# Transformer block: windowed and differential attention, then gated convolutional feed-forward layer

A Trainium2 kernel in Tile, and a series of changes to it. Each change is traced through the code, then its result is given.

The kernel runs one transformer block on 512 tokens of width 1024. Most fp32 matmul operands are split into a high half by a ScalarE copy and a low half by a VectorE subtraction, and TensorE sums three products of the halves. The feed-forward up projection walks 11 column groups J; each group multiplies seven block products (p1, m5, m6, p2, m7, p3, p4) with `mul_slot`, folds them with `behind`, and applies convolution taps and Gelu. Weight halves rotate through `WB` slots of the tags whi and wlo, while other large buffers hand one slot from tile to tile under a shared tag. Between a `man.enter_context` whose `manual_schedule` lists the four compute engines and its `man.close()` these engines keep the order of the code, and the framework adds the semaphores for each read and write.

## The inputs

The reference program's inputs, by name, type and shape:

~~~text
x: float32 [1, 512, 1024]
c: float32 [1, 1024]
w_ada: float32 [1, 1024, 6144]
b_ada: float32 [1, 6144]
norm1_g: float32 [1, 1024]
w_in: float32 [1, 1024, 4352]
swa_sinks: float32 [1, 8]
diff_lambda: float32 [1, 4, 64]
diff_subln_g: float32 [1, 128]
w_branch_swa: float32 [1, 512, 1024]
w_branch_diff: float32 [1, 512, 1024]
w_out: float32 [1, 1024, 1024]
norm2_g: float32 [1, 1024]
w_up: float32 [1, 1024, 5632]
conv_w: float32 [1, 3, 2816]
conv_b: float32 [1, 2816]
w_down: float32 [1, 2816, 1024]
final_g: float32 [1024]
~~~

## The kernel

This version passes the check below. Parts that the changes do not touch are left out, as marked.

~~~python
from contextlib import ExitStack
import concourse.bass as bass
import concourse.tile as tile
from concourse import mybir
from concourse.masks import make_identity
from concourse._compat import with_exitstack
F32 = mybir.dt.float32
F32R = mybir.dt.float32r
AF = mybir.ActivationFunctionType
ALU = mybir.AluOpType
PSUM = bass.MemoryType.PSUM
P = 128
D = 1024
S = 512
KT = D // P
NT = S // P
DFF = 2816
FT = DFF // P
EPS = 1e-6
NEG = -1e30
LAM_INIT = 0.2
SWA_PAIRS = 4
DIFF_HEADS = 4
WB = 4
HP = 100000
ST = 6
ADA_EVERY = 7
ADA_EASY = 20
ADA_START = 16
G1_AT = 12
STAT_LAG = 10
NORM_LAG = 16
SWA_FILL = (0, 3, 6, 2, 2, 2, 2, 3)
DIFF_FILL = (3, 2, 4, 2)
NCOL = 161
TILE_QA, TILE_QD, TILE_KD, TILE_GA, TILE_GD = -2, 2, 6, 10, 18
# ... lines 37 to 56 left out
):
# ... lines 58 to 60 left out
    def pool(name, bufs=1, space=None, stack=ctx):
        kw = {} if space is None else {"space": space}
        return stack.enter_context(tc.tile_pool(name=name, bufs=bufs, reuse_waits="tile", **kw))
# ... lines 64 to 67 left out
    def bank(tag, bufs, shape, name, dt=F32):
        return ps.tile(shape, dt, tag=tag, bufs=bufs, name=name)
    def fbank(name):
        return bank("f", 2, [P, S], name)
    def sbank(name, shape=(P, S)):
        return bank("s", 3, list(shape), name)
    def tbank(name, shape=(P, S)):
        return bank("t", 2, list(shape), name)
    def vbank(name):
        return bank("v", 1, [P, S], name)
    def raw_tile(shape, name):
        return wp.tile(shape, F32, tag="raw", bufs=4, name=name)
    def split_pair(raw, shape, name):
        hi = wp.tile(shape, F32R, tag="whi", bufs=WB, name=name + "_h")
        lo = wp.tile(shape, F32R, tag="wlo", bufs=WB, name=name + "_l")
        split(hi, lo, raw)
        return hi, lo
    def split(hi, lo, src):
        nc.scalar.copy(hi, src)
        nc.vector.tensor_sub(lo, src, hi.bitcast(F32))
    def mm3(o, lh, ll, rh, rl, start, stop):
        nc.tensor.matmul(o, lh, rh, start=start, stop=False)
        nc.tensor.matmul(o, lh, rl, start=False, stop=False)
        nc.tensor.matmul(o, ll, rh, start=False, stop=stop)
    def mm3_rows(groups):
        for a, b, start, stop in ((0, 0, True, False), (0, 1, False, False), (1, 0, False, True)):
            for o, lhs, rhs in groups:
                nc.tensor.matmul(o, lhs[a], rhs[b], start=start, stop=stop)
    ident = cpool.tile([P, P], F32, name="ident")
    make_identity(nc, ident)
    ones = cpool.tile([P, P], F32, name="ones")
    nc.gpsimd.memset(ones, 1.0)
    warm = cpool.tile([P, 1], F32, name="warm")
    nc.vector.memset(warm, 0.0)
    nc.scalar.activation(warm, warm, AF.Exp)
    mhalf = cpool.tile([P, 4], F32, name="mhalf")
    nc.gpsimd.memset(mhalf, -0.5)
    cols = cpool.tile([P, NCOL], F32, name="cols")
    nc.scalar.dma_start(cols, columns)
# ... lines 107 to 109 left out
    sink = cpool.tile([P, 8], F32, name="sink")
    lamv = cpool.tile([P, 4, 64], F32, name="lamv")
    def rstd_start(ssq, n, d, wpool, plus=None):
        ms = wpool.tile([P, n], F32, tag="rs_a", bufs=3, name="ms")
        if plus is None:
            nc.vector.tensor_scalar(ms, ssq, 1.0 / d, EPS, ALU.mult, ALU.add)
        else:
            nc.vector.scalar_tensor_tensor(ms, ssq, 1.0 / d, plus, ALU.mult, ALU.add)
        r0 = wpool.tile([P, n], F32, tag="rs_c", bufs=3, name="r0")
        nc.gpsimd.tensor_tensor(r0, ms, mhalf[:, :n], ALU.pow)
        return ms, r0
    def rstd_end(dst, ms, r0, n, wpool):
        t = wpool.tile([P, n], F32, tag="rs_b", bufs=3, name="rt")
        if n == 1:
            nc.vector.scalar_tensor_tensor(t, r0, r0, ms, ALU.mult, ALU.mult)
        else:
            nc.vector.tensor_mul(t, r0, r0)
            nc.vector.tensor_mul(t, t, ms)
        nc.vector.scalar_tensor_tensor(dst, t, -3.0, r0, ALU.add, ALU.mult)
    def root_start(ssq, d, wpool, plus):
        r0 = wpool.tile([P, 1], F32, tag="rs_c", bufs=3, name="r0")
        nc.scalar.activation(r0, ssq, AF.Sqrt, bias=plus, scale=1.0 / d)
        ms = wpool.tile([P, 1], F32, tag="rs_a", bufs=3, name="ms")
        nc.vector.scalar_tensor_tensor(ms, ssq, 1.0 / d, plus, ALU.mult, ALU.add)
        return ms, r0
    def root_end(dst, ms, r0, wpool):
        nc.vector.reciprocal(r0, r0)
        rstd_end(dst, ms, r0, 1, wpool)
    def root_table(behind):
        nc.scalar.activation(warm, behind, AF.Sqrt, scale=0.0)
    def rstd_m2(dst, ssq, n, d, wpool, plus=None):
        rstd_end(dst, *rstd_start(ssq, n, d, wpool, plus), n, wpool)
    def parts_of(n):
        a = big.tile([P, 6, S], F32R, tag=f"h{n}A", name=f"hT{n}A")
        b = big.tile([P, 2, S], F32R, tag=f"h{n}B", name=f"hT{n}B")
        return [a[:, k] for k in range(6)] + [b[:, k] for k in range(2)]
# ... lines 146 to 148 left out
    xT = big.tile([P, KT // 2, 2 * S], F32, tag="qa", name="xT")
    adaw, w0, wts = {}, {}, {}
    def load_ada(k):
        if k % 4 < 2:
            adaw[k] = big.tile([P, 2, D], F32, tag=("outh", "outl")[k % 4], name=f"adaw{k}")
        else:
            adaw[k] = pp.tile([P, 2, D], F32, tag="adaw", bufs=2, name=f"adaw{k}")
# ... lines 156 to 158 left out
    def load_w0(k):
        w0[k] = raw_tile([P, D], f"w0_{k}")
        nc.sync.dma_start(w0[k], w_first[k])
    def x_of(k):
        return xT[:, k // 2, k % 2 * S : k % 2 * S + S]
# ... lines 164 to 175 left out
    FEATURES = {0: 0, 5: 1, 1: 2, 2: 3}
    TOKENS = {3: 0, 4: 1, 6: 2, 7: 3}
    man = ExitStack()
    man.enter_context(tc.manual_schedule(engines={nc.vector.engine, nc.scalar.engine, nc.tensor.engine, nc.gpsimd.engine}))
    def keep_warm(n):
        for i in range(n):
            nc.tensor.matmul(acc[5][:, :P], ones, ones, start=True, stop=True)
    keep_warm(10)
    cs = cpool.tile([P, 8], F32, name="cs")
# ... lines 185 to 188 left out
    csb = big.tile([P, D], F32, tag="row", name="csb")
# ... lines 190 to 197 left out
    cb = cpool.tile([P, 8], F32, name="cb")
    nc.vector.tensor_mul(cb, bsc1, n1g)
    nc.vector.tensor_copy(csb[:, :S], acc[0])
    mods = {k: pp.tile([P, 16], F32, tag="mod", bufs=3, name=f"mod{k}") for k in range(KT)}
    def mod_rows(k, j):
        a = adaw[k][:, j]
        nc.vector.tensor_tensor_reduce(a, a, csb, 1.0, 0.0, ALU.mult, ALU.add, mods[k][:, 2 + j : 3 + j])
    def mod_end(k, sums):
        m = mods[k]
        nc.scalar.activation(m[:, 0:1], sums[0], AF.Identity, bias=cb[:, k : k + 1], scale=n1g[:, k : k + 1])
        nc.scalar.activation(m[:, 1:2], sums[1], AF.Identity, bias=bsh[:, k : k + 1])
    def split_hi(k):
        pl, nb = (wp, WB) if k % 2 == 0 else (pp, 2)
        wts[k] = [pl.tile([P, D], F32R, tag=g, bufs=nb, name=f"{g}0{k}") for g in ("whi", "wlo")]
        nc.scalar.copy(wts[k][0], w0[k])
    def split_lo(k):
        nc.vector.tensor_sub(wts[k][1], w0[k], wts[k][0].bitcast(F32))
    NB = P
# ... lines 216 to 229 left out
    sqs = [pp.tile([P, 2 * S], F32, tag="sq", bufs=4, name=f"sq{p}") for p in range(KT // 2)]
# ... lines 231 to 239 left out
    rst = pp.tile([P, NT], F32, name="rst")
# ... lines 241 to 245 left out
    rstb = pp.tile([P, S], F32, name="rstb")
    hfs, tiles = {}, {}
    ALL = slice(0, S)
    def scale_x(k, sl=ALL):
        nc.vector.tensor_mul(x_of(k)[:, sl], x_of(k)[:, sl], (rstb if k else acc[7])[:, sl])
    def h_tile(k, which, sl=ALL):
        if k not in hfs:
            hfs[k] = pp.tile([P, S], F32, tag="hf", bufs=2, name=f"hf{k}")
        dst = (hTh[k], hfs[k])[which]
        tiles[k] = nc.scalar.activation(dst[:, sl], x_of(k)[:, sl], AF.Identity, bias=mods[k][:, 1:2], scale=mods[k][:, 0:1])
    def h_low(k):
        tiles[k, 0] = nc.vector.tensor_sub(hTl[k], hfs[k], hTh[k].bitcast(F32))
# ... lines 258 to 302 left out
    qsc = cpool.tile([P, 4], F32, name="qsc")
# ... lines 304 to 306 left out
    dsw = cpool.tile([P, 256], F32, name="dsw")
# ... lines 308 to 310 left out
    ddf = cpool.tile([P, 512], F32, name="ddf")
    nc.gpsimd.iota(ddf, [[1, 512]], base=-384, channel_multiplier=-1, allow_small_or_imprecise_dtypes=True)
    nc.gpsimd.affine_select(ddf, ddf, [[-1, 512]], ALU.is_ge, NEG, base=384, channel_multiplier=1)
    va = big.tile([P, NT, P], F32, tag="kvB", name="va")
# ... lines 315 to 318 left out
    qa = big.tile([P, 4, 2, S], F32R, tag="qa", name="qa")
    ka = big.tile([P, 2, S], F32R, tag="kvA", name="ka")
    outa = [big.tile([P, 4, S], F32R, tag=f"out{g}", name=f"outa{g}") for g in "hl"]
    def evac(hi, lo, src, scale=None):
        if scale is None:
            nc.scalar.copy(hi, src)
# ... lines 325 to 328 left out
    def evac_q(i):
        evac(qa[:, i, 0], qa[:, i, 1], acc6[i], qsc[:, i : i + 1])
    evac(ka[:, 0], ka[:, 1], acc[0])
    evac(qa[:, 0, 0], qa[:, 0, 1], acc[1], qsc[:, 0:1])
    vv = [big.tile([P, DIFF_HEADS, S], F32R, tag=f"vv{g}", name=f"vv{g}") for g in "hl"]
    vaT = big.tile([P, S], F32, tag="sq2", name="vaT")
    def keep_v(i):
        t = TOKENS[i] * P
        evac(*(v[:, :, t : t + P] for v in vv), acc[i].rearrange("p (h d) -> p h d", d=P))
# ... lines 338 to 343 left out
    def turn_va():
        pv = tbank("pva")
        for t in range(NT):
            nc.tensor.transpose(pv[:, t * P : (t + 1) * P], vaT[:, t * P : (t + 1) * P], ident)
        nc.scalar.copy(va.rearrange("p t d -> p (t d)"), pv)
    with tc.issue_after(tiles[KT - 1, 0].ins):
        nsink = cpool.tile([P, 8], F32, name="nsink")
        nc.vector.tensor_scalar_mul(nsink, sink, -1.0)
    def load_tile(n, name):
        r = raw_tile([P, KT, P], name)
        nc.sync.dma_start(r, w_tiles[n])
        return split_pair(r, [P, KT, P], name)
# ... lines 356 to 359 left out
    def prefetch(most=2):
        while units and len(loaded) < most:
            load, run = units.pop(0)
            loaded.append((load(), run))
# ... lines 364 to 387 left out
    def after(n, fn):
        later.append([n, fn])
    def steps(o, wts, rhs, nk, k0=0, cl=slice(0, P)):
        wh, wl = wts
        for k in range(nk):
            mm3(o, wh[:, k, cl], wl[:, k, cl], rhs[0][k0 + k], rhs[1][k0 + k], k == 0, k == nk - 1)
            if k < nk - 1:
                yield
# ... lines 396 to 398 left out
    def swa_scores(i, n0):
        if n0 == 0:
            c = pairs[i] = Pair()
            c.mx, c.nm, c.lsum, c.es = (
                ap.tile([P, 2, NT], F32, tag=t, bufs=2, name=f"{t}{i}") for t in ("mx", "nm", "lsum", "es")
            )
            c.sb = [ap.tile([P, 2, P], F32, tag="st0", bufs=2, name=f"st{i}_0")]
            c.sb += [ap.tile([P, 2, 256], F32, tag="st", bufs=ST, name=f"st{i}_{n}") for n in range(1, NT)]
# ... lines 407 to 448 left out
    def swa_transpose(i, j):
        c = pairs[i]
        pt = ap.tile([P, 1024], F32, tag=("aTh", "aTl")[j], bufs=2, name=f"pT{i}_{j}")
# ... lines 452 to 474 left out
        def q(wts):
            o = fbank(f"pqa{i}")
            yield from steps(o, wts, hT, KT)
            evac(qa[:, i, 0], qa[:, i, 1], o, qsc[:, i : i + 1])
        units.append((lambda: load_tile(TILE_QA + i, f"wqa{i}"), q))
    def add_head(h):
        def q(wts):
            t = heads[h] = ap.tile([P, 4, S], F32R, tag="qk", bufs=2, name=f"qk{h}")
            o = fbank(f"pq{h}")
            yield from steps(o, wts, hT, KT)
            evac(t[:, 0], t[:, 1], o, 2.0 ** (2 * h - 1))
        def k(wts):
            t = heads[h]
            o = fbank(f"pk{h}")
            yield from steps(o, wts, hT, KT)
            evac(t[:, 2], t[:, 3], o)
        for run, n in ((q, TILE_QD), (k, TILE_KD)):
            units.append((lambda n=n: load_tile(n + h, f"w{n}_{h}"), run))
    AW = 384
    def diff_scores(*ss):
# ... lines 495 to 511 left out
        for s, sps, w in ops:
            h, n = divmod(s, NT)
            mx = ap.tile([P, 2], F32, tag="dmx", bufs=3, name=f"dmx{h}_{n}")
            pm = []
            for m in range(2):
                st = ap.tile([P, w], F32, tag="st", bufs=ST, name=f"sd{h}_{n}_{m}")
# ... lines 518 to 523 left out
    def diff_softmax(s):
        with tc.high_priority(offset=HP):
# ... lines 526 to 528 left out
            lsum = ap.tile([P, 2], F32, tag="dls", bufs=3, name=f"dls{h}_{n}")
# ... lines 530 to 539 left out
    def diff_transpose(s):
        h, n = divmod(s, NT)
        if n == 0:
            aTs[h] = [ap.tile([P, 1664], F32R, tag=g, bufs=2, name=f"{g}{h}") for g in ("aTh", "aTl")]
# ... lines 544 to 549 left out
    def diff_values(h):
# ... lines 551 to 559 left out
        sq = big.tile([P, S], F32, tag="sq2", name=f"sq{h}")
        of = big.tile([P, S], F32, tag=("kvA", "kvB")[h % 2], name=f"of{h}")
        nc.scalar.activation(sq, o, AF.Square)
        nc.scalar.activation(of, o, AF.Copy, scale=sublnc)
        def stats():
# ... lines 565 to 567 left out
            rs = ap.tile([P, NT], F32, tag="drs", bufs=2, name=f"drs{h}")
# ... lines 569 to 577 left out
    late_mod = cpool.tile([P, 32], F32, name="late_mod")
# ... lines 579 to 587 left out
        def gate(wts):
            o = fbank(f"pga{j}")
            yield from steps(o, wts, hT, KT)
            nc.scalar.activation(ta[:, j], o, AF.Tanh, scale=0.5)
# ... lines 592 to 601 left out
        def branch(wts):
            o = fbank(f"pA{j}")
            rhs = [[outa[b][:, k] for k in range(4)] for b in range(2)]
            yield from steps(o, wts, rhs, 4, cl=slice(j % 2 * P, j % 2 * P + P))
            nc.vector.scalar_tensor_tensor(ta[:, j], ta[:, j], 1.0, o, ALU.add, ALU.mult)
# ... lines 607 to 621 left out
    with tc.issue_after(pairs[0].last.ins):
        swa_softmax(0)
        lp = cpool.tile([P, 2, 64], F32, name="lp")
        ls = cpool.tile([P, 2], F32, name="ls")
        nlam = cpool.tile([P, 1], F32, name="nlam")
# ... lines 627 to 652 left out
    ta = big.tile([P, KT, S], F32, tag="qa", name="ta")
# ... lines 654 to 688 left out
    def gpart(i, shape, name, dt=F32):
        if i < 2:
            return big.tile(shape, dt, tag=("vvh", "vvl")[i], name=name)
        return bp.tile(shape, dt, tag=f"gT{i}", name=name)
    mg = [[bp.tile([P, 2, S], F32R, tag="gx", bufs=5, name=f"mg{i}{b}") for b in "hl"] for i in range(2)]
    mg += [[bp.tile([P, 2, S], F32R, tag="gx", bufs=5, name="mg2h"), bp.tile([P, 2, S], F32R, tag="y", name="mg2l")]]
    mg += [[bp.tile([P, 2, S], F32R, tag="fgb", name="mg3h"), gpart(5, [P, 2, S], "mg3l", F32R)]]
# ... lines 696 to 701 left out
    nc.vector.tensor_scalar_mul(g1c, g1c, 0.5)
    def spread_half(dst, src, name, hf):
        pr = tbank(f"{name}{hf}")
        for k in range(4):
            nc.tensor.transpose(pr[:, k * P : (k + 1) * P], src[:, 4 * hf + k : 4 * hf + k + 1].to_broadcast([P, P]), ident)
        nc.scalar.copy(dst[:, hf * S : (hf + 1) * S], pr)
    def spread_rows(dst, src, name):
        for hf in range(2):
            spread_half(dst, src, name, hf)
    after(G1_AT, lambda: spread_rows(g1b, g1c, "pg1"))
    def add_gate_d(j):
        def gate(wts):
            o = fbank(f"pgd{j}")
            yield from steps(o, wts, hT, KT)
            tds[j] = tdall[:, j % 3]
            nc.scalar.activation(tds[j], o, AF.Tanh, scale=0.5)
# ... lines 718 to 749 left out
    man.close()
    def brow(dst, src):
        nc.gpsimd.dma_start(dst, src.partition_broadcast(P))
    TAIL = 3
# ... lines 754 to 757 left out
    g2row = big.tile([P, D], F32, tag="row", name="g2row")
    spread_rows(g2row, g2c, "pg2")
    g2b = [g2row[:, hf * S : (hf + 1) * S] for hf in range(2)]
    x1 = big.tile([P, NT, D], F32, tag="qa", name="x1")
    for t in range(NT):
        nc.sync.dma_start(x1[:, t], xd[t * P : (t + 1) * P, :])
    def eight(name):
        return [
            [tbank(name + "0"), tbank(name + "1")],
            [fbank(name + "2"), fbank(name + "3")],
            [sbank(name + "4"), sbank(name + "5")],
            [sbank(name + "6"), vbank(name + "7")],
        ]
    def load_rows(src, k, name, gate):
        r = raw_tile([P, D], name)
        nc.sync.dma_start(r, src[k * P : (k + 1) * P, :])
        nc.vector.tensor_mul(r, r, gate)
        return split_pair(r, [P, D], name)
# ... lines 776 to 797 left out
    bh = big.tile([P, 3, 4, 256], F32R, tag="hhA", name="bh")
    bl = big.tile([P, 3, 4, 256], F32R, tag="hlA", name="bl")
# ... lines 800 to 802 left out
    def add_and_stat(acc, dst, x, wpool, name):
        ss = []
        for hf in range(2):
            sl = slice(hf * S, (hf + 1) * S)
            nc.vector.tensor_add(dst[:, sl], x[:, sl], acc[hf])
            sq = wpool.tile([P, S], F32, tag="sq2", bufs=1, name=f"sq{name}{hf}")
            s1 = wpool.tile([P, 1], F32, tag="ss2", bufs=8, name=f"ss{name}{hf}")
# ... lines 810 to 813 left out
        rs = wpool.tile([P, 1], F32, tag="rs2", bufs=4, name=f"rs{name}")
        rstd_m2(rs, ss[1], 1, D, wpool, plus=ss[0])
        return rs
    NPR, H = FT // 2, S // 2
    upw = wup.rearrange("(h a p) n -> p h a n", h=2, a=4)
    def upblock(J, m, h):
        c0 = m * DFF + 2 * J * P
        return upw[:, h, :, c0 : c0 + 2 * P]
    early_w = [
        big.tile([P, 2, 4, 256], F32R, tag=g, name=f"early{i}") for i, g in enumerate(("kvA", "kvB", "outh", "outl"))
    ]
    W, R = {}, {}
    def load_raw(dst, blocks):
        nc.sync.dma_start(dst, upblock(*blocks[0]))
        for blk in blocks[1:]:
            nc.gpsimd.dma_start(dst, upblock(*blk), accum_op=ALU.add)
        return dst
    def gx4(name):
        return bp.tile([P, 4, 256], F32, tag="gx", bufs=5, name=name)
    def load_a(J, h):
        R[J, "a1%d" % (h + 1)] = load_raw(raw_tile([P, 4, 256], f"wa{J}_{h}"), [(J, 0, h)])
    def load_s1(J):
        R[J, "s1"] = load_raw(gx4(f"s1_{J}"), [(J, 1, 0), (J, 1, 1)])
    def load_s3(J):
        R[J, "s3"] = load_raw(gx4(f"s3_{J}"), [(J, 1, 0), (J, 0, 0)])
    def load_a22(J):
        R[J, "a22"] = load_raw(gx4(f"a22_{J}"), [(J, 1, 1)])
    SRC = dict(p1="a11", m5="s1", m6="s1", p2="a12", m7="s3", p3="s1", p4="a22")
    def sum_w(J, name):
        src = R[J, SRC[name]]
        nc.vector.tensor_add(src, src, R[J, "a11" if name == "m6" else "a12"])
    def cast_w(J, name):
        W[J, name] = [
            wp.tile([P, 4, 256], F32R, tag=g, bufs=WB, name=f"{name}_{J}_{g}") for g in ("whi", "wlo")
        ]
        nc.scalar.copy(W[J, name][0], R[J, SRC[name]])
    def low_w(J, name):
        hi, lo = W[J, name]
        nc.vector.tensor_sub(lo, R[J, SRC[name]], hi.bitcast(F32))
    def prep(J, name, dst=None):
        if dst is not None:
            split(dst[0], dst[1], R[J, SRC[name]])
            W[J, name] = dst
            return
        if name in ("m6", "p3"):
            sum_w(J, name)
        cast_w(J, name)
        low_w(J, name)
    load_a(0, 0)
    load_a(0, 1)
# ... lines 864 to 866 left out
    t1n = st[:, 1]
    R[0, "s1"] = load_raw(st[:, 0], [(0, 1, 0), (0, 1, 1)])
    for i, name in enumerate(("p1", "p2")):
        prep(0, name, (early_w[i][:, 0], early_w[i][:, 1]))
        W[1, name] = early_w[2 + i][:, 0], early_w[2 + i][:, 1]
    tt = [
        big.tile([P, 2, 4, 256], F32R, tag=g, name=f"t{i + 1}") for i, g in enumerate(("kvA", "kvB", "outh", "outl"))
    ]
    b11, b21 = (big.tile([P, 4, 256], F32, tag=f"h{g}B", name=f"braw{n}") for g, n in (("h", "11"), ("l", "21")))
# ... lines 876 to 879 left out
    T = dict(
        p1=(bh[:, 0], bl[:, 0]), p2=(bh[:, 1], bl[:, 1]), p3=(bh[:, 2], bl[:, 2]),
        m5=(tt[0][:, 0], tt[0][:, 1]), m6=(tt[1][:, 0], tt[1][:, 1]), m7=(tt[2][:, 0], tt[2][:, 1]),
        p4=(tt[3][:, 0], tt[3][:, 1]),
    )
    def psum(J, name):
        if name in ("m5", "p3"):
            b, h = bV, J % 2
        elif name == "p2":
# ... lines 889 to 892 left out
    av = {}
    def mul_slot(J, name, us=(0, 1)):
        o = psum(J, name)
        wh, wl = W[J, name]
        bh_, bl_ = T[name]
        for u in us:
            cu = slice(u * P, (u + 1) * P)
            for k in range(4):
                for x, (w, b) in enumerate(((wh, bh_), (wh, bl_), (wl, bh_))):
                    nc.tensor.matmul(
                        o[u], w[:, k, cu], b[:, k], start=name in ("p1", "m5", "p2") and k == 0 and x == 0,
                        stop=k == 3 and x == 2, skip_group_check=True,
                    )
    def conv_bias(J, u):
        j = 2 * J + u
        nc.scalar.activation(grow(j), av[J][:, u], AF.Identity, bias=cv[:, 66 + j : 67 + j], scale=cv[:, 44 + j : 45 + j])
    def conv_taps(J, u):
        j, a, cc = 2 * J + u, av[J][:, u], grow(2 * J + u)
        nc.vector.scalar_tensor_tensor(cc[:, 1:], a[:, : S - 1], cv[:, 22 + j : 23 + j], cc[:, 1:], ALU.mult, ALU.add)
        nc.vector.scalar_tensor_tensor(cc[:, 2:], a[:, : S - 2], cv[:, j : j + 1], cc[:, 2:], ALU.mult, ALU.add)
    def conv_gelu(J, u):
        nc.scalar.activation(grow(2 * J + u), grow(2 * J + u), AF.Gelu)
    def conv(J, u):
        conv_bias(J, u)
        conv_taps(J, u)
        conv_gelu(J, u)
    def behind(J, name):
        o = [] if name == "c22" else psum(J, name)
        g2 = g22[:, J % 2] if name in ("m5", "m7", "c22") else None
        if name == "p1":
            av[J] = big.tile([P, 2, S], F32, tag=("hhB", "hlB")[J % 2], name=f"a{J}")
        a = av[J]
        lo, hi = slice(0, H), slice(H, S)
        for u in range(2):
            cc = grow(2 * J + u)
            if name == "p1":
                nc.scalar.copy(a[:, u, lo], o[u])
            elif name == "m5":
                nc.scalar.copy(g2[:, u], o[u])
            elif name == "m6":
                nc.scalar.copy(a[:, u, hi], o[u])
            elif name == "p2":
                nc.vector.tensor_add(a[:, u, lo], a[:, u, lo], o[u])
            elif name == "m7":
                nc.vector.scalar_tensor_tensor(g2[:, u], g2[:, u], -1.0, o[u], ALU.mult, ALU.subtract)
            elif name == "p3":
                nc.vector.tensor_add(a[:, u, hi], a[:, u, hi], o[u])
            elif name == "p4":
                nc.vector.scalar_tensor_tensor(cc[:, lo], o[u], -1.0, cc[:, lo], ALU.mult, ALU.mult)
            elif name == "c22":
                nc.vector.tensor_mul(cc[:, hi], cc[:, hi], g2[:, u])
        if name == "p4":
            nc.vector.tensor_sub(grow(2 * J)[:, hi], grow(2 * J + 1)[:, hi], grow(2 * J)[:, hi])
    def out_step(t, k, hfs=(0, 1)):
        wh, wl = wo[k]
        a, b = (m[k][:, t * P : (t + 1) * P] for m in (mgh, mgl))
        for hf in hfs:
            sl = slice(hf * S, (hf + 1) * S)
            nc.tensor.matmul(oacc[t][hf], a, wh[:, sl], start=k == 0, stop=False)
            nc.tensor.matmul(oacc[t][hf], a, wl[:, sl], start=False, stop=False)
        for hf in hfs:
            sl = slice(hf * S, (hf + 1) * S)
            nc.tensor.matmul(oacc[t][hf], b, wh[:, sl], start=False, stop=k == KT - 1)
    ssq, r2, xns = {}, {}, {}
    def add_x(t, hf):
        sl = slice(hf * S, (hf + 1) * S)
        nc.vector.tensor_add(x1[:, t, sl], x1[:, t, sl], oacc[t][hf])
    def square2(t, hfs=(0, 1)):
        for hf in hfs:
            sq = big.tile([P, S], F32, tag="sq2", name=f"sqo{t}{hf}")
            ssq[t, hf] = bp.tile([P, 1], F32, tag="ss2", bufs=8, name=f"sso{t}{hf}")
            nc.scalar.activation(sq, x1[:, t, hf * S : (hf + 1) * S], AF.Square, accum_out=ssq[t, hf])
            if hf == 0:
                nc.vector.tensor_scalar(ssq[t, 0], ssq[t, 0], 1.0 / D, EPS, ALU.mult, ALU.add)
    def norm_a(t):
        r2[t] = root_start(ssq[t, 1], D, bp, ssq[t, 0])
    def norm_b(t):
        rs = bp.tile([P, 1], F32, tag="rs2", bufs=4, name=f"rso{t}")
        root_end(rs, *r2[t], bp)
        xns[t] = xnp[t // 2][:, t % 2]
        return rs
    def norm_c(t, rs):
        nc.vector.tensor_scalar_mul(xns[t], x1[:, t], rs)
    def norm_halves(t, rs):
        nc.vector.tensor_scalar_mul(xns[t][:, :S], x1[:, t, :S], rs)
        nc.scalar.activation(xns[t][:, S:], x1[:, t, S:], AF.Copy, scale=rs)
    def turn2(t, g):
        tp = tbank(f"th{t}_{g}", (P, 2, 256))
        for kk in range(2):
            for u in range(2):
                nc.tensor.transpose(
                    tp[:, kk, u * P : (u + 1) * P], xns[t + u][:, (2 * g + kk) * P : (2 * g + kk + 1) * P], ident
                )
        return tp
    def mod_one(dst, tp, g, kk, on_vector=False):
        k = 2 * g + kk
        if on_vector:
            nc.vector.tensor_scalar(dst[:, kk], tp[:, kk], a2c[:, k : k + 1], s2c[:, k : k + 1], ALU.mult, ALU.add)
        else:
            nc.scalar.activation(dst[:, kk], tp[:, kk], AF.Identity, bias=s2c[:, k : k + 1], scale=a2c[:, k : k + 1])
    def ks(g):
        return slice(2 * (g % 2), 2 * (g % 2) + 2)
    def early(g, part):
        src = (b11, b21)[g // 2][:, ks(g)]
        hi, lo = bh[:, g // 2, ks(g)], bl[:, g // 2, ks(g)]
        if part == "act":
            mod_one(src, tps[g], g, 0)
        elif part == "vec":
            mod_one(src, tps[g], g, 1, True)
        elif part == "hi":
            nc.scalar.copy(hi, src)
        else:
            nc.vector.tensor_sub(lo, src, hi.bitcast(F32))
    def hi_t(i, src, q=slice(0, 4)):
        nc.scalar.copy(tt[i][:, 0, q], src[:, q])
    def lo_t(i, src, q=slice(0, 4)):
        nc.vector.tensor_sub(tt[i][:, 1, q], src[:, q], tt[i][:, 0, q].bitcast(F32))
    for k in range(KT - TAIL):
# ... lines 1011 to 1013 left out
    man = ExitStack()
    man.enter_context(tc.manual_schedule(engines={nc.vector.engine, nc.scalar.engine, nc.tensor.engine, nc.gpsimd.engine}))
    V, q0, q1 = nc.vector, ks(0), ks(1)
    def hi_early(i):
        nc.scalar.copy(W[1, f"p{i}"][0], R[1, f"a1{i}"])
    def lo_early(i, q):
        hi, lo = W[1, f"p{i}"]
        V.tensor_sub(lo[:, q], R[1, f"a1{i}"][:, q], hi[:, q].bitcast(F32))
    hi_early(1)
    lo_early(1, slice(0, 4))
    cast_w(0, "m5")
    low_w(0, "m5")
    hi_early(2)
    for k in last:
        out_step(0, k)
    add_x(0, 0)
    add_x(0, 1)
    square2(0)
    lo_early(2, q0)
    norm_a(0)
    lo_early(2, q1)
    norm_c(0, norm_b(0))
    for k in last:
        out_step(1, k)
    add_x(1, 0)
    add_x(1, 1)
    square2(1)
    sum_w(0, "m6")
    norm_a(1)
    norm_c(1, norm_b(1))
    for k in last:
        out_step(2, k)
    add_x(2, 0)
# ... lines 1047 to 1057 left out
    early(1, "vec")
    early(0, "hi")
    early(1, "act")
    early(1, "hi")
    norm_a(2)
    early(0, "lo")
    add_x(3, 0)
    early(1, "lo")
    square2(3, (0,))
    add_x(3, 1)
    square2(3, (1,))
    for g in (2, 3):
        tps[g] = turn2(0, g)
    mul_slot(0, "p1")
    early(2, "vec")
    norm_a(3)
    early(3, "vec")
    for g in (2, 3):
        early(g, "act")
        early(g, "hi")
    norm_halves(2, norm_b(2))
    rs_last = norm_b(3)
    norm_halves(3, rs_last)
    early(2, "lo")
    early(3, "lo")
# ... lines 1083 to 1089 left out
    load_a22(1)
    gT = [gpart(i, [P, min(4, FT - 4 * i), S], f"gT{i}") for i in range(6)]
    gT4 = [g.rearrange("p (q a) s -> p q a s", a=2) for g in gT]
    def grow(j):
        return gT[j // 4][:, j % 4]
    fgb = bp.tile([P, D], F32, tag="fgb", name="fgbr")
    pairs2 = bp.tile([P, 2 * S], F32, tag="y", name="pairs2")
    g22 = pairs2.rearrange("p (b u n) -> p b u n", b=2, u=2)
    tps = {g: turn2(2, g) for g in (0, 1)}
    mul_slot(0, "p2", (0,))
    for g in (0, 1):
        for kk in range(2):
            mod_one(b12[:, ks(g)], tps[g], g, kk)
    for g in (2, 3):
        tps[g] = turn2(2, g)
    mul_slot(0, "p2", (1,))
    mul_slot(1, "p1", (1,))
    mul_slot(1, "p2")
    bV += [tbank("up6"), tbank("up7")]
    for q in (q0, q1):
        V.tensor_sub(t1n[:, q], b11[:, q], b12[:, q])
    hi_t(0, t1n, q0)
    for kk in range(2):
        mod_one(b22[:, q0], tps[2], 2, kk)
    hi_t(0, t1n, q1)
    for kk in range(2):
        mod_one(b22[:, q1], tps[3], 3, kk)
    cast_w(0, "m6")
    lo_t(0, t1n, q0)
    lo_t(0, t1n, q1)
    mul_slot(0, "m5")
    for q in (q0, q1):
        V.scalar_tensor_tensor(t1n[:, q], t1n[:, q], -1.0, b22[:, q], ALU.mult, ALU.subtract)
        hi_t(1, t1n, q)
    behind(0, "p1")
    nc.scalar.copy(bh[:, 2], b22)
    nc.scalar.activation(warm, rs_last, AF.Gelu, scale=0.0)
    low_w(0, "m6")
    lo_t(1, t1n, q0)
    lo_t(1, t1n, q1)
    mul_slot(0, "m6")
    sum_w(0, "p3")
    cast_w(0, "p3")
    V.tensor_sub(bl[:, 2], b22, bh[:, 2].bitcast(F32))
    behind(0, "m5")
    V.tensor_sub(b12, b22, b12)
    hi_t(2, b12)
    low_w(0, "p3")
    mul_slot(0, "p3")
    V.scalar_tensor_tensor(b21, t1n, -1.0, b21, ALU.mult, ALU.subtract)
    cast_w(0, "m7")
    lo_t(2, b12)
    behind(0, "m6")
# ... lines 1143 to 1146 left out
    cast_w(1, "m5")
    low_w(1, "m5")
    behind(0, "p3")
    mul_slot(1, "m5")
    cast_w(0, "p4")
    sum_w(1, "m6")
    low_w(0, "p4")
    behind(0, "p2")
    behind(0, "m7")
    mul_slot(0, "p4")
    behind(1, "p1")
    cast_w(1, "m6")
    conv_bias(0, 0)
    low_w(1, "m6")
    mul_slot(1, "m6")
    behind(1, "m5")
    sum_w(1, "p3")
    conv_bias(0, 1)
    conv_taps(0, 0)
    cast_w(1, "p3")
    low_w(1, "p3")
    behind(1, "m6")
    cast_w(1, "m7")
    conv_taps(0, 1)
    mul_slot(1, "p3")
    low_w(1, "m7")
    conv_gelu(0, 0)
    conv_gelu(0, 1)
    mul_slot(1, "m7")
    load_a(2, 0)
    cast_w(2, "p1")
    behind(0, "c22")
    low_w(2, "p1")
    behind(0, "p4")
    behind(1, "p2")
    mul_slot(2, "p1")
    behind(1, "p3")
    cast_w(1, "p4")
    load_s1(2)
    load_a(2, 1)
    load_s3(2)
    load_a22(2)
    cast_w(2, "m5")
    low_w(1, "p4")
    behind(1, "m7")
    conv_bias(1, 0)
    conv_bias(1, 1)
    low_w(2, "m5")
    mul_slot(1, "p4")
    sum_w(2, "m6")
    conv_taps(1, 0)
    cast_w(2, "m6")
    low_w(2, "m6")
    behind(2, "p1")
    cast_w(2, "p2")
    low_w(2, "p2")
    conv_gelu(1, 0)
    conv_taps(1, 1)
    conv_gelu(1, 1)
    behind(1, "c22")
    behind(1, "p4")
    man.close()
    slots = [(J, n) for J in range(2, NPR) for n in ("p1", "m5", "m6", "p2", "m7", "p3", "p4")][1:]
    ahead = [x for x in slots if x not in W]
    loads = []
    for J in range(3, NPR):
        loads += [(J, lambda J=J, f=f: f(J)) for f in (lambda J: load_a(J, 0), load_s1, lambda J: load_a(J, 1), load_s3, load_a22)]
    for x in range(2):
        prep(*ahead.pop(0))
    rows_at = (44,)
    for i, (J, name) in enumerate(slots):
        if i == 20:
            late = ExitStack()
            late.enter_context(tc.manual_schedule(engines={nc.vector.engine, nc.gpsimd.engine}))
        if i in rows_at:
            late = ExitStack()
            late.enter_context(tc.manual_schedule(engines={nc.vector.engine}))
        while loads and loads[0][0] <= J + 1:
            loads.pop(0)[1]()
        mul_slot(J, name)
        behind(J, name)
        if name == "p3":
            conv(J, 0)
            conv(J, 1)
            behind(J, "c22")
        if i == 20:
            brow(fgb, final_g)
            late.close()
        if i in rows_at:
            nc.vector.tensor_scalar_mul(fgb, fgb, -0.5)
            late.close()
        if ahead:
            prep(*ahead.pop(0))
    root_table(grow(FT - 1)[:, 0:1])
    grp = [(p, min(p + 2, NPR)) for p in range(0, NPR, 2)]
    wd4 = wdown.rearrange("(q a p) n -> p q a n", a=2, p=P)
    dX, dZ, dY, dW = eight("dc")
    cbuf = [big.tile([P, 2048], F32, tag=g, name=f"chain_{g}") for g in ("kvA", "kvB", "outh", "outl")]
# ... lines 1245 to 1248 left out
    s2 = big.tile([P, NPR, H], F32, tag="hhA", name="s2")
    s4 = big.tile([P, NPR, H], F32, tag="hlA", name="s4")
    second = {g: big.tile([P, 2, S], F32, tag=t, name=f"b22_{g}") for g, t in enumerate(("hhB", "hlB"))}
    m1 = pairs2.rearrange("p (t n) -> p t n", n=S)
    e = cbuf[1][:, 1024:2048].rearrange("p (t n) -> p t n", n=S)
    e2 = cbuf[3][:, 1024:2048].rearrange("p (t n) -> p t n", n=S)
    def wblock(g, a, hf):
        return wd4[:, grp[g][0] : grp[g][1], a, hf * S : (hf + 1) * S]
    def ablock(g, a, hf):
        return gT4[g][:, :, a, hf * H : (hf + 1) * H]
    def streamed(g):
        r = raw_tile([P, grp[g][1] - grp[g][0], S], f"b21_{g}")
        nc.sync.dma_start(r, wblock(g, 1, 0))
        return r
    def seconds(g):
        if g not in second:
            second[g] = raw_tile([P, grp[g][1] - grp[g][0], S], f"b22_{g}")
        nc.sync.dma_start(second[g], wblock(g, 1, 1))
        return second[g]
    def thirds(g):
        return second[g]
    for g in range(len(grp)):
        nc.sync.dma_start(chain[g], wblock(g, 0, 0))
    def chained(g):
        return chain[g]
    def add_s2(g):
        nc.vector.tensor_add(s2[:, grp[g][0] : grp[g][1]], ablock(g, 0, 1), ablock(g, 0, 0))
    def add_s4(g):
        sl = slice(*grp[g])
        nc.vector.tensor_sub(s4[:, sl], s2[:, sl], ablock(g, 1, 0))
    def add_s3(g):
        nc.vector.tensor_sub(ablock(g, 0, 1), s2[:, slice(*grp[g])], ablock(g, 1, 1))
    passes = [
# ... lines 1282 to 1284 left out
        ("p2", dX, streamed, lambda g: ablock(g, 1, 0), None, None),
        ("p3", dZ, seconds, lambda g: s4[:, slice(*grp[g])], (0, 1), None),
        ("m7", dW, thirds, lambda g: ablock(g, 0, 1), None, None),
        ("p4", dW, chained, lambda g: ablock(g, 1, 1), None, None),
    ]
    first = {"m1", "m5", "m6", "m7"}
    parts = {}
    def square(t, hf):
        sq = big.tile([P, S], F32, tag="sq2", name=f"sqd{t}{hf}")
        s1 = bp.tile([P, 1], F32, tag="ss2", bufs=8, name=f"ssd{t}{hf}")
        nc.scalar.activation(sq, x1[:, t, hf * S : (hf + 1) * S], AF.Square, accum_out=s1)
        parts[t, hf] = s1
    def stat_start(t):
        a, b = parts[t, 0], parts[t, 1]
        nc.vector.tensor_scalar(a, a, 1.0 / D, EPS, ALU.mult, ALU.add)
        parts[t] = root_start(b, D, bp, a)
    def stat_end(t):
        rs = bp.tile([P, 1], F32, tag="rs2", bufs=4, name=f"rsd{t}")
        root_end(rs, *parts[t], bp)
        return rs
    def res(t, hf):
        return x1[:, t, hf * S : (hf + 1) * S]
    def gate(hf):
        return g2b[hf]
    def after_pass(name):
        V = nc.vector
        two = range(2)
        if name == "m1":
            for u in two:
                nc.scalar.copy(m1[:, u], dX[u])
        elif name == "m6":
            for u in two:
                yield lambda u=u: V.tensor_sub(e[:, u], dY[u], m1[:, u])
            for u in two:
                yield lambda u=u: V.tensor_sub(e2[:, u], e[:, u], dZ[u])
            for u in two:
                yield lambda u=u: V.tensor_mul(m1[:, u], e[:, u], gate(0))
            for u in two:
                yield lambda u=u: V.tensor_sub(res(2 + u, 0), res(2 + u, 0), m1[:, u])
        elif name == "m7":
            for u in two:
                yield lambda u=u: V.tensor_sub(e2[:, u], e2[:, u], dW[u])
            for u in two:
                yield lambda u=u: V.tensor_mul(e2[:, u], e2[:, u], gate(1))
            for u in two:
                def add(u=u):
                    nc.gpsimd.dma_start(res(2 + u, 1), e2[:, u], accum_op=ALU.add)
                    square(2 + u, 1)
                yield add
            for u in two:
                def gain(u=u):
                    stat_start(u)
                    V.tensor_mul(e2[:, u], res(2 + u, 1), fgb[:, S:])
                yield gain
            for u in two:
                def row(u=u):
                    nc.scalar.activation(x1[:, u], x1[:, u], AF.Copy, scale=stat_end(u))
                    nc.sync.dma_start(od[u * P : (u + 1) * P, :], x1[:, u])
                yield row
        elif name == "p3":
# ... lines 1345 to 1347 left out
                yield lambda u=u: V.tensor_mul(e[:, u], e[:, u], gate(1))
            for u in two:
                def add(u=u):
                    nc.gpsimd.dma_start(res(u, 1), e[:, u], accum_op=ALU.add)
                    square(u, 1)
                yield add
            for u in two:
                yield lambda u=u: V.tensor_mul(res(u, 1), res(u, 1), fgb[:, S:])
        elif name == "p2":
            for u in two:
                yield lambda u=u: V.tensor_mul(m1[:, u], dX[u], gate(0))
            for u in two:
                def add(u=u):
                    nc.gpsimd.dma_start(res(u, 0), m1[:, u], accum_op=ALU.add)
                    square(u, 0)
                yield add
            for u in two:
                yield lambda u=u: V.tensor_mul(res(u, 0), res(u, 0), fgb[:, :S])
    def last_mul(u, src, sl=slice(0, S)):
        nc.vector.tensor_mul(m1[:, u, sl], src[:, sl], gate(0)[:, sl])
    def last_add(u, sl=slice(0, S)):
        nc.vector.tensor_add(res(2 + u, 0)[:, sl], res(2 + u, 0)[:, sl], m1[:, u, sl])
    def last_square(u, sl=slice(0, S)):
        sq = big.tile([P, S], F32, tag="sq2", name=f"sqe{u}_{sl.start}")
        s1 = bp.tile([P, 1], F32, tag="ss2", bufs=8, name=f"sse{u}_{sl.start}")
        nc.scalar.activation(sq[:, sl], res(2 + u, 0)[:, sl], AF.Square, accum_out=s1)
        return s1
    def last_gain(u, sl=slice(0, S)):
        nc.vector.tensor_mul(m1[:, u, sl], res(2 + u, 0)[:, sl], fgb[:, sl])
    def partial(s1, plus=EPS):
        nc.vector.tensor_scalar(s1, s1, 1.0 / D, plus, ALU.mult, ALU.add)
        return s1
    def last_scale(u, rs):
        nc.vector.tensor_scalar_mul(res(2 + u, 0), m1[:, u], rs)
        nc.sync.dma_start(od[(2 + u) * P : (3 + u) * P, :S], res(2 + u, 0))
    def last_scale2(u, rs, q):
        nc.scalar.activation(res(2 + u, 1), e2[:, u], AF.Copy, scale=rs)
        q.dma_start(od[(2 + u) * P : (3 + u) * P, S:], res(2 + u, 1))
    def last_rows(todo):
        man = ExitStack()
        man.enter_context(
            tc.manual_schedule(engines={nc.vector.engine, nc.scalar.engine, nc.tensor.engine, nc.gpsimd.engine})
        )
        c0, c1 = slice(0, H), slice(H, S)
        part = [partial(parts[2 + u, 1]) for u in range(2)]
        for g in todo:
            multiply(len(passes) - 1, g, 0)
# ... lines 1395 to 1401 left out
        last_mul(1, dW[1])
        r0 = root_start(s0, D, bp, part[0])
        rs0 = bp.tile([P, 1], F32, tag="rs2", bufs=4, name="rse0")
        root_end(rs0, *r0, bp)
        last_add(1)
        last_scale2(0, rs0, nc.sync)
        s1 = last_square(1, c0)
        nc.vector.scalar_tensor_tensor(res(2, 0), res(2, 0), rs0, fgb[:, :S], ALU.mult, ALU.mult)
        nc.sync.dma_start(od[2 * P : 3 * P, :S], res(2, 0))
        last_mul(1, dY[1], c1)
        last_add(1, c1)
        s2 = last_square(1, c1)
        partial(s1, part[1])
        last_gain(1)
        r1 = root_start(s2, D, bp, s1)
        rs1 = bp.tile([P, 1], F32, tag="rs2", bufs=4, name="rse1")
        root_end(rs1, *r1, bp)
        last_scale(1, rs1)
        last_scale2(1, rs1, nc.scalar)
        man.close()
    ops = {}
    def prepare(i, g):
# ... lines 1424 to 1426 left out
        wh = wp.tile([P, n, S], F32R, tag="whi", bufs=WB, name=f"{name}wh{g}")
        wl = wp.tile([P, n, S], F32R, tag="wlo", bufs=WB, name=f"{name}wl{g}")
        ax = bp.tile([P, 2, n, H], F32R, tag="gx", bufs=5, name=f"{name}a{g}")
        ah, al = ax[:, 0], ax[:, 1]
        split(ah, al, a_of(g))
        split(wh, wl, w)
        if add is not None:
            nc.gpsimd.dma_start(w, wblock(g, *add), accum_op=ALU.add)
        if extra is not None:
            extra(g)
        ops[i, g] = ah, al, wh, wl
    def multiply(i, g, u, sl=slice(0, S), o=None, fresh=False):
        name, bank2 = passes[i][:2]
        ah, al, wh, wl = ops[i, g]
# ... lines 1441 to 1450 left out
    NG = len(grp)
    HOLD = 3
    EACH = {3: (0, 2, 2, 2, 1, 1), 4: (0, 0, 1, 1, 2, 2), 5: (0, 0, 2, 2, 2, 2), 6: (0, 0, 2, 2, 3, 3)}
# ... lines 1454 to 1472 left out
_INS = [
# ... lines 1474 to 1476 left out
_OUTS = [((1, 512, 1024), "float32")]
def kernel(**inputs):
# ... lines 1479 to 1500 left out
    for name in _INS:
        a = _np.ascontiguousarray(laid[name])
        arrays[f"in_{name}_dram"] = a
        args.append(nc.dram_tensor(f"in_{name}_dram", a.shape, mybir.dt.from_np(a.dtype), kind="ExternalInput").ap())
    for i, (shape, dtype) in enumerate(_OUTS):
        dt = mybir.dt.from_np(_np.dtype(dtype))
        args.append(nc.dram_tensor(f"out_{i}_dram", shape, dt, kind="ExternalOutput").ap())
# ... lines 1508 to 1512 left out
~~~

## The check

Each version is built for the chip and then run in the instruction-level simulator with its race detector on. The run must end, and the outputs must be finite and agree with the reference within bounds. A version can fail by a data race (a PSUM bank conflict among them), a semaphore race, a deadlock, NaN or inf, wrong values, a read of memory that it has not written, or a refusal by the build. The simulator fills memory that was never written with NaN and refuses most reads of bytes that still belong to an earlier tile. Tile gives a tile its slot at its first write; tiles of one tag take their slots in the order in which the code first writes them, while other ready work may be reordered; a deadlock over slots is found when the kernel is built.

## Change 1, to the kernel above

This one passes the check and is taken as given; some later changes start from it.

~~~diff
--- before.py
+++ after.py
@@ -21,7 +21,7 @@
 LAM_INIT = 0.2
 SWA_PAIRS = 4
 DIFF_HEADS = 4
-WB = 4
+WB = 3
 HP = 100000
 ST = 6
 ADA_EVERY = 7
@@ -84,7 +84,7 @@
         return hi, lo
     def split(hi, lo, src):
         nc.scalar.copy(hi, src)
-        nc.vector.tensor_sub(lo, src, hi.bitcast(F32))
+        return nc.vector.tensor_sub(lo, src, hi.bitcast(F32))
     def mm3(o, lh, ll, rh, rl, start, stop):
         nc.tensor.matmul(o, lh, rh, start=start, stop=False)
         nc.tensor.matmul(o, lh, rl, start=False, stop=False)
@@ -100,6 +100,7 @@
     warm = cpool.tile([P, 1], F32, name="warm")
     nc.vector.memset(warm, 0.0)
     nc.scalar.activation(warm, warm, AF.Exp)
+    hold = cpool.tile([P, 1], F32, name="hold")
     mhalf = cpool.tile([P, 4], F32, name="mhalf")
     nc.gpsimd.memset(mhalf, -0.5)
     cols = cpool.tile([P, NCOL], F32, name="cols")
@@ -852,9 +853,8 @@
         nc.vector.tensor_sub(lo, R[J, SRC[name]], hi.bitcast(F32))
     def prep(J, name, dst=None):
         if dst is not None:
-            split(dst[0], dst[1], R[J, SRC[name]])
             W[J, name] = dst
-            return
+            return split(dst[0], dst[1], R[J, SRC[name]])
         if name in ("m6", "p3"):
             sum_w(J, name)
         cast_w(J, name)
@@ -867,8 +867,12 @@
     t1n = st[:, 1]
     R[0, "s1"] = load_raw(st[:, 0], [(0, 1, 0), (0, 1, 1)])
     for i, name in enumerate(("p1", "p2")):
-        prep(0, name, (early_w[i][:, 0], early_w[i][:, 1]))
+        early_low = prep(0, name, (early_w[i][:, 0], early_w[i][:, 1]))
         W[1, name] = early_w[2 + i][:, 0], early_w[2 + i][:, 1]
+    m5w = bp.tile([P, 2, 4, 256], F32R, tag="m5w", name="m5w")
+    prep(0, "m5", (m5w[:, 0], m5w[:, 1]))
+    with tc.issue_after(early_low.ins):
+        sum_w(0, "m6")
     tt = [
         big.tile([P, 2, 4, 256], F32R, tag=g, name=f"t{i + 1}") for i, g in enumerate(("kvA", "kvB", "outh", "outl"))
     ]
@@ -1021,24 +1025,19 @@
         V.tensor_sub(lo[:, q], R[1, f"a1{i}"][:, q], hi[:, q].bitcast(F32))
     hi_early(1)
     lo_early(1, slice(0, 4))
-    cast_w(0, "m5")
-    low_w(0, "m5")
-    hi_early(2)
     for k in last:
         out_step(0, k)
     add_x(0, 0)
     add_x(0, 1)
     square2(0)
-    lo_early(2, q0)
     norm_a(0)
-    lo_early(2, q1)
+    hi_early(2)
     norm_c(0, norm_b(0))
     for k in last:
         out_step(1, k)
     add_x(1, 0)
     add_x(1, 1)
     square2(1)
-    sum_w(0, "m6")
     norm_a(1)
     norm_c(1, norm_b(1))
     for k in last:
@@ -1061,6 +1060,7 @@
     early(1, "hi")
     norm_a(2)
     early(0, "lo")
+    nc.gpsimd.tensor_copy(hold, r2[2][0])
     add_x(3, 0)
     early(1, "lo")
     square2(3, (0,))
@@ -1097,6 +1097,7 @@
     g22 = pairs2.rearrange("p (b u n) -> p b u n", b=2, u=2)
     tps = {g: turn2(2, g) for g in (0, 1)}
     mul_slot(0, "p2", (0,))
+    lo_early(2, slice(0, 4))
     for g in (0, 1):
         for kk in range(2):
             mod_one(b12[:, ks(g)], tps[g], g, kk)
@@ -1328,7 +1329,7 @@
                 yield lambda u=u: V.tensor_mul(e2[:, u], e2[:, u], gate(1))
             for u in two:
                 def add(u=u):
-                    nc.gpsimd.dma_start(res(2 + u, 1), e2[:, u], accum_op=ALU.add)
+                    V.tensor_add(res(2 + u, 1), res(2 + u, 1), e2[:, u])
                     square(2 + u, 1)
                 yield add
             for u in two:
@@ -1348,7 +1349,7 @@
                 yield lambda u=u: V.tensor_mul(e[:, u], e[:, u], gate(1))
             for u in two:
                 def add(u=u):
-                    nc.gpsimd.dma_start(res(u, 1), e[:, u], accum_op=ALU.add)
+                    V.tensor_add(res(u, 1), res(u, 1), e[:, u])
                     square(u, 1)
                 yield add
             for u in two:
@@ -1358,7 +1359,7 @@
                 yield lambda u=u: V.tensor_mul(m1[:, u], dX[u], gate(0))
             for u in two:
                 def add(u=u):
-                    nc.gpsimd.dma_start(res(u, 0), m1[:, u], accum_op=ALU.add)
+                    V.tensor_add(res(u, 0), res(u, 0), m1[:, u])
                     square(u, 0)
                 yield add
             for u in two:
@@ -1372,13 +1373,11 @@
         s1 = bp.tile([P, 1], F32, tag="ss2", bufs=8, name=f"sse{u}_{sl.start}")
         nc.scalar.activation(sq[:, sl], res(2 + u, 0)[:, sl], AF.Square, accum_out=s1)
         return s1
-    def last_gain(u, sl=slice(0, S)):
-        nc.vector.tensor_mul(m1[:, u, sl], res(2 + u, 0)[:, sl], fgb[:, sl])
     def partial(s1, plus=EPS):
         nc.vector.tensor_scalar(s1, s1, 1.0 / D, plus, ALU.mult, ALU.add)
         return s1
-    def last_scale(u, rs):
-        nc.vector.tensor_scalar_mul(res(2 + u, 0), m1[:, u], rs)
+    def last_final(u, rs):
+        nc.vector.scalar_tensor_tensor(res(2 + u, 0), res(2 + u, 0), rs, fgb[:, :S], ALU.mult, ALU.mult)
         nc.sync.dma_start(od[(2 + u) * P : (3 + u) * P, :S], res(2 + u, 0))
     def last_scale2(u, rs, q):
         nc.scalar.activation(res(2 + u, 1), e2[:, u], AF.Copy, scale=rs)
@@ -1406,17 +1405,15 @@
         last_add(1)
         last_scale2(0, rs0, nc.sync)
         s1 = last_square(1, c0)
-        nc.vector.scalar_tensor_tensor(res(2, 0), res(2, 0), rs0, fgb[:, :S], ALU.mult, ALU.mult)
-        nc.sync.dma_start(od[2 * P : 3 * P, :S], res(2, 0))
         last_mul(1, dY[1], c1)
         last_add(1, c1)
         s2 = last_square(1, c1)
         partial(s1, part[1])
-        last_gain(1)
+        last_final(0, rs0)
         r1 = root_start(s2, D, bp, s1)
         rs1 = bp.tile([P, 1], F32, tag="rs2", bufs=4, name="rse1")
         root_end(rs1, *r1, bp)
-        last_scale(1, rs1)
+        last_final(1, rs1)
         last_scale2(1, rs1, nc.scalar)
         man.close()
     ops = {}
~~~

## Change 2, to the kernel above

~~~diff
--- before.py
+++ after.py
@@ -21,7 +21,7 @@
 LAM_INIT = 0.2
 SWA_PAIRS = 4
 DIFF_HEADS = 4
-WB = 4
+WB = 3
 HP = 100000
 ST = 6
 ADA_EVERY = 7
@@ -100,6 +100,7 @@
     warm = cpool.tile([P, 1], F32, name="warm")
     nc.vector.memset(warm, 0.0)
     nc.scalar.activation(warm, warm, AF.Exp)
+    hold = cpool.tile([P, 1], F32, name="hold")
     mhalf = cpool.tile([P, 4], F32, name="mhalf")
     nc.gpsimd.memset(mhalf, -0.5)
     cols = cpool.tile([P, NCOL], F32, name="cols")
@@ -869,6 +870,9 @@
     for i, name in enumerate(("p1", "p2")):
         prep(0, name, (early_w[i][:, 0], early_w[i][:, 1]))
         W[1, name] = early_w[2 + i][:, 0], early_w[2 + i][:, 1]
+    m5w = bp.tile([P, 2, 4, 256], F32R, tag="m5w", name="m5w")
+    prep(0, "m5", (m5w[:, 0], m5w[:, 1]))
+    sum_w(0, "m6")
     tt = [
         big.tile([P, 2, 4, 256], F32R, tag=g, name=f"t{i + 1}") for i, g in enumerate(("kvA", "kvB", "outh", "outl"))
     ]
@@ -1021,24 +1025,19 @@
         V.tensor_sub(lo[:, q], R[1, f"a1{i}"][:, q], hi[:, q].bitcast(F32))
     hi_early(1)
     lo_early(1, slice(0, 4))
-    cast_w(0, "m5")
-    low_w(0, "m5")
-    hi_early(2)
     for k in last:
         out_step(0, k)
     add_x(0, 0)
     add_x(0, 1)
     square2(0)
-    lo_early(2, q0)
+    hi_early(2)
     norm_a(0)
-    lo_early(2, q1)
     norm_c(0, norm_b(0))
     for k in last:
         out_step(1, k)
     add_x(1, 0)
     add_x(1, 1)
     square2(1)
-    sum_w(0, "m6")
     norm_a(1)
     norm_c(1, norm_b(1))
     for k in last:
@@ -1061,6 +1060,7 @@
     early(1, "hi")
     norm_a(2)
     early(0, "lo")
+    nc.gpsimd.tensor_copy(hold, r2[2][0])
     add_x(3, 0)
     early(1, "lo")
     square2(3, (0,))
@@ -1106,6 +1106,7 @@
     mul_slot(1, "p1", (1,))
     mul_slot(1, "p2")
     bV += [tbank("up6"), tbank("up7")]
+    lo_early(2, slice(0, 4))
     for q in (q0, q1):
         V.tensor_sub(t1n[:, q], b11[:, q], b12[:, q])
     hi_t(0, t1n, q0)
@@ -1328,7 +1329,7 @@
                 yield lambda u=u: V.tensor_mul(e2[:, u], e2[:, u], gate(1))
             for u in two:
                 def add(u=u):
-                    nc.gpsimd.dma_start(res(2 + u, 1), e2[:, u], accum_op=ALU.add)
+                    V.tensor_add(res(2 + u, 1), res(2 + u, 1), e2[:, u])
                     square(2 + u, 1)
                 yield add
             for u in two:
@@ -1348,7 +1349,7 @@
                 yield lambda u=u: V.tensor_mul(e[:, u], e[:, u], gate(1))
             for u in two:
                 def add(u=u):
-                    nc.gpsimd.dma_start(res(u, 1), e[:, u], accum_op=ALU.add)
+                    V.tensor_add(res(u, 1), res(u, 1), e[:, u])
                     square(u, 1)
                 yield add
             for u in two:
@@ -1358,7 +1359,7 @@
                 yield lambda u=u: V.tensor_mul(m1[:, u], dX[u], gate(0))
             for u in two:
                 def add(u=u):
-                    nc.gpsimd.dma_start(res(u, 0), m1[:, u], accum_op=ALU.add)
+                    V.tensor_add(res(u, 0), res(u, 0), m1[:, u])
                     square(u, 0)
                 yield add
             for u in two:
~~~

The change sets WB to 3, prepares the first m5 weights early in m5w, moves hi_early(2) and lo_early(2, ...) later, and turns three accumulating DMAs into vector additions. Two things are to be checked: whether every whi and wlo slot is released by reads issued ahead of the write that waits for it, and whether both halves of W[1, "p2"] are written before mul_slot(1, "p2") reads them.

(1, m5) stands behind `mul_slot(0, "m6")`, (0, p4) behind `mul_slot(0, "p3")`, (1, p4) behind `mul_slot(1, "p3")`, (2, m5) behind `mul_slot(1, "m7")`, and (2, p2) behind `mul_slot(1, "p4")`. `m5w` takes no such slot. The rotation holds here.

`W[1, "p2"]` is `early_w[3][:, 0]` and `early_w[3][:, 1]`, a tile of the tag "outl", which `outa[1]` also carries. `hi_early(2)` makes the first write, so the tile takes the slot, but it fills only `[:, 0]`. The sole remaining low write, `lo_early(2, slice(0, 4))`, now follows `mul_slot(1, "p2")` and the `bV` line.

`mul_slot(1, "p2")` loops over `(wh, bh_), (wh, bl_), (wl, bh_)`, so its third matmul, at u = 0 and k = 0, already reads `wl`. Those bytes were not written by `early_w[3]` and still belong to the earlier tile. The later write is ordered after the read, not before it. A chip would multiply stale data as weights.

Verdict: it reads memory that it has not written, or goes out of bounds.

Result: the version read memory that it had not written, or went out of bounds.

~~~text
RuntimeError: Attempt to read data for sbuf tensor early3_2963 (id: 409) accessed memory that's potentially conflicting with
  - outal_572 (line 322, id: 86)
~~~

## Change 3, on top of change 1

~~~diff
--- before.py
+++ after.py
@@ -966,13 +966,12 @@
             sq = big.tile([P, S], F32, tag="sq2", name=f"sqo{t}{hf}")
             ssq[t, hf] = bp.tile([P, 1], F32, tag="ss2", bufs=8, name=f"sso{t}{hf}")
             nc.scalar.activation(sq, x1[:, t, hf * S : (hf + 1) * S], AF.Square, accum_out=ssq[t, hf])
-            if hf == 0:
-                nc.vector.tensor_scalar(ssq[t, 0], ssq[t, 0], 1.0 / D, EPS, ALU.mult, ALU.add)
     def norm_a(t):
-        r2[t] = root_start(ssq[t, 1], D, bp, ssq[t, 0])
+        nc.vector.tensor_scalar(ssq[t, 0], ssq[t, 0], 1.0 / D, EPS, ALU.mult, ALU.add)
+        r2[t] = rstd_start(ssq[t, 1], 1, D, bp, plus=ssq[t, 0])
     def norm_b(t):
         rs = bp.tile([P, 1], F32, tag="rs2", bufs=4, name=f"rso{t}")
-        root_end(rs, *r2[t], bp)
+        rstd_end(rs, *r2[t], 1, bp)
         xns[t] = xnp[t // 2][:, t % 2]
         return rs
     def norm_c(t, rs):
@@ -1031,14 +1030,16 @@
     add_x(0, 1)
     square2(0)
     norm_a(0)
+    norm_c(0, norm_b(0))
     hi_early(2)
-    norm_c(0, norm_b(0))
     for k in last:
         out_step(1, k)
     add_x(1, 0)
     add_x(1, 1)
     square2(1)
+    lo_early(2, q0)
     norm_a(1)
+    lo_early(2, q1)
     norm_c(1, norm_b(1))
     for k in last:
         out_step(2, k)
@@ -1060,7 +1061,6 @@
     early(1, "hi")
     norm_a(2)
     early(0, "lo")
-    nc.gpsimd.tensor_copy(hold, r2[2][0])
     add_x(3, 0)
     early(1, "lo")
     square2(3, (0,))
~~~

The change computes the second norm with rstd_start and rstd_end, drops the copy into hold, and adds two half-range lo_early(2, ...) calls before the existing full-range one. Two things are to be checked: whether rstd_end returns the factor, sign and scale included, that root_end returned, and whether R[1, "a12"] and the high half of W[1, "p2"] are the same at every lo_early(2, ...) call.

`root_start` takes `AF.Sqrt` of `ssq / d + plus`, and `root_end` inverts it and calls `rstd_end(dst, ms, r0, 1, wpool)`. `rstd_start` with `plus` forms the same `ms` and raises it to `mhalf`, which is -0.5. Either way `rstd_end` gets r0 near ms^-0.5, forms t = r0·r0·ms near 1, and returns (t - 3)·r0, near -2·r0. `ssq[t, 0]` is scaled by 1/D and given EPS once, now in `norm_a`, which runs once for each t from 0 to 3. The dropped copy read `r2[2][0]` into `hold`, which no printed line reads. Sign and scale of the factor are unchanged.

`sum_w` writes `R[J, SRC[name]]`, which is "s1" for m6 and p3; "a12" enters only as an addend. `hi_early(2)` fills the high half of `W[1, "p2"]` before `lo_early(2, q0)`. `q0` and `q1` are chunks 0:2 and 2:4, and the later call covers 0:4. Each call computes `R[1, "a12"]` minus that same high half, so the full call rewrites equal values, and `mul_slot(1, "p2")` follows all three.

Verdict: it passes the check.

Result: the version passed the check.

## Change 4, on top of change 1

~~~diff
--- before.py
+++ after.py
@@ -1187,25 +1187,20 @@
     load_a(2, 1)
     load_s3(2)
     load_a22(2)
+    conv_taps(1, 0)
     cast_w(2, "m5")
-    low_w(1, "p4")
-    behind(1, "m7")
-    conv_bias(1, 0)
-    conv_bias(1, 1)
+    conv_gelu(1, 0)
     low_w(2, "m5")
-    mul_slot(1, "p4")
     sum_w(2, "m6")
-    conv_taps(1, 0)
+    behind(2, "p1")
+    conv_taps(1, 1)
     cast_w(2, "m6")
+    conv_gelu(1, 1)
     low_w(2, "m6")
-    behind(2, "p1")
+    behind(1, "c22")
+    behind(1, "p4")
     cast_w(2, "p2")
     low_w(2, "p2")
-    conv_gelu(1, 0)
-    conv_taps(1, 1)
-    conv_gelu(1, 1)
-    behind(1, "c22")
-    behind(1, "p4")
     man.close()
     slots = [(J, n) for J in range(2, NPR) for n in ("p1", "m5", "m6", "p2", "m7", "p3", "p4")][1:]
     ahead = [x for x in slots if x not in W]
@@ -1238,7 +1233,6 @@
             late.close()
         if ahead:
             prep(*ahead.pop(0))
-    root_table(grow(FT - 1)[:, 0:1])
     grp = [(p, min(p + 2, NPR)) for p in range(0, NPR, 2)]
     wd4 = wdown.rearrange("(q a p) n -> p q a n", a=2, p=P)
     dX, dZ, dY, dW = eight("dc")
@@ -1298,10 +1292,10 @@
     def stat_start(t):
         a, b = parts[t, 0], parts[t, 1]
         nc.vector.tensor_scalar(a, a, 1.0 / D, EPS, ALU.mult, ALU.add)
-        parts[t] = root_start(b, D, bp, a)
+        parts[t] = rstd_start(b, 1, D, bp, plus=a)
     def stat_end(t):
         rs = bp.tile([P, 1], F32, tag="rs2", bufs=4, name=f"rsd{t}")
-        root_end(rs, *parts[t], bp)
+        rstd_end(rs, *parts[t], 1, bp)
         return rs
     def res(t, hf):
         return x1[:, t, hf * S : (hf + 1) * S]
~~~

The change reorders the end of the manual sequence, takes low_w(1, "p4"), behind(1, "m7"), both conv_bias(1, ...) calls and mul_slot(1, "p4") out of it, and moves stat_start and stat_end to rstd_start and rstd_end. Two things are to be checked: whether grow(2) and grow(3) hold bias results before conv_taps(1, ...) updates them, and whether p4's bank holds its complete product when behind(1, "p4") reads it.

`conv_bias(1, u)` writes all of `grow(2 + u)` from `av[1]`, and `conv_taps(1, u)` then updates it in place with `cc[:, 1:]` as both input and output. `av[1]` is created in `behind(1, "p1")`, and from there to `man.close()` every line is printed. With both `conv_bias(1, ...)` calls gone, the first access to `grow(2)` is the read in `conv_taps(1, 0)`.

`grow(2)` is `gT[0][:, 2]`. `gT[0]` took its slot of the tag "vvh" when `conv_bias(0, 0)` wrote `gT[0][:, 0]`, and `conv_bias(0, 1)` wrote `gT[0][:, 1]`. Rows 2 and 3 received nothing, so their bytes still belong to the slot's earlier tile. The first VectorE instruction of `conv_taps(1, 0)` reads those of row 2; a chip would add taps to stale data.

The p4 product is a second fault: `mul_slot(1, "p4")` is gone and the later loop starts at J = 2, so `behind(1, "p4")` would read a bank without it, and `behind(1, "c22")` a `g22` half without m7. Both come after `conv_taps(1, 0)` in VectorE's order, so the unwritten read is met first.

Verdict: it reads memory that it has not written, or goes out of bounds.

Result: the version read memory that it had not written, or went out of bounds.

~~~text
RuntimeError: Attempt to read data for sbuf tensor gT0_3357 (id: 460) accessed memory that's potentially conflicting with
  - xn0_2871 (line 692, id: 376)
~~~

## Change 5, on top of change 1

~~~diff
--- before.py
+++ after.py
@@ -1124,7 +1124,6 @@
         hi_t(1, t1n, q)
     behind(0, "p1")
     nc.scalar.copy(bh[:, 2], b22)
-    nc.scalar.activation(warm, rs_last, AF.Gelu, scale=0.0)
     low_w(0, "m6")
     lo_t(1, t1n, q0)
     lo_t(1, t1n, q1)
@@ -1161,28 +1160,33 @@
     low_w(1, "m6")
     mul_slot(1, "m6")
     behind(1, "m5")
-    sum_w(1, "p3")
     conv_bias(0, 1)
     conv_taps(0, 0)
+    sum_w(1, "p3")
+    conv_taps(0, 1)
     cast_w(1, "p3")
-    low_w(1, "p3")
+    conv_gelu(0, 0)
     behind(1, "m6")
     cast_w(1, "m7")
-    conv_taps(0, 1)
+    low_w(1, "p3")
     mul_slot(1, "p3")
+    conv_gelu(0, 1)
     low_w(1, "m7")
-    conv_gelu(0, 0)
-    conv_gelu(0, 1)
     mul_slot(1, "m7")
     load_a(2, 0)
     cast_w(2, "p1")
     behind(0, "c22")
-    low_w(2, "p1")
     behind(0, "p4")
     behind(1, "p2")
+    low_w(2, "p1")
     mul_slot(2, "p1")
     behind(1, "p3")
     cast_w(1, "p4")
+    conv_bias(1, 0)
+    conv_bias(1, 1)
+    low_w(1, "p4")
+    behind(1, "m7")
+    mul_slot(1, "p4")
     load_s1(2)
     load_a(2, 1)
     load_s3(2)
~~~

The change removes the Gelu warm-up, reorders the convolution steps, and issues conv_bias(1, ...), low_w(1, "p4"), behind(1, "m7") and mul_slot(1, "p4") before load_s1(2), leaving the later calls in place. Two things are to be checked: whether g22 and p4's bank each contain their contribution exactly once when read, and whether every whi and wlo slot is released by reads issued ahead of its next cast_w.

`behind(1, "m5")` copies its bank into `g22[:, 1]`; call it g. `behind(1, "m7")` computes -g - o from m7's bank o. This now runs before `load_s1(2)` and again after `low_w(1, "p4")` further down. The second run gives g + o - o', with o' the bank at that time, so the wanted -g - o is lost, and `behind(1, "c22")` multiplies by the second result.

`mul_slot(1, "p4")` also runs twice, 12 matmuls per `u` each time, and "p4" is not among the names that set `start`. The page "PSUM — Partial Sum Buffer" of the Trainium skill states that a matmul without the first flag adds where the bit is set. The first run sets those bits, and no other `mul_slot` stands between the two. `behind(1, "p4")` therefore reads the product added twice.

(2, p1) follows `mul_slot(1, "m6")`, (1, p4) follows `mul_slot(1, "p3")`, (2, m5) follows `mul_slot(1, "m7")`, (2, m6) follows `mul_slot(2, "p1")`, and (2, p2) follows both p4 runs. The slots hold; group 1 of the feed-forward is numerically wrong.

Verdict: it gives wrong values.

Result: the version gave wrong values.

~~~text
output 0 (1, 512, 1024): relative error 4.991e-01 (under 2e-2 is asked for); farthest at (0, 297, 326): -84.65325927734375 for 67.96916198730469
~~~
